# Compressed-block attention: both heads of a pair packed into one padded transpose, with the compressed values duplicated at a second partition offset

A Trainium2 kernel in Tile, reviewed for correctness before it was run.

## The reference

~~~python
import jax
import jax.numpy as jnp
from jax import lax
import numpy as np
D_MODEL = 1024
BATCH = 1
SEQ = 256
DEPTH = 2
HEAD_DIM = 64
ROPE_DIM = HEAD_DIM // 4
ROPE_THETA = 500000.0
NORM_EPS = 1e-6
ATTN_SCALE = HEAD_DIM ** -0.5
NEG_INF = -1e30
FORCE_SCORE = 1e4
Q_CHUNK = 128
A_HEADS = 6
A_WIDTH = A_HEADS * HEAD_DIM
A_PATTERNS = ((128, 1), (512, 4), (2048, 16))
A_BLOCK = 128
B_HEADS = 4
B_WIDTH = B_HEADS * HEAD_DIM
CMP_BLOCK = 32
CMP_STRIDE = 16
CMP_HIDDEN = 128
SEL_BLOCK = 64
SEL_TOP = 16
WIN_SIZE = 512
WIN_BLOCK = 128
C_HEADS = 4
C_WIDTH = C_HEADS * HEAD_DIM
MOBA_BLOCK = 256
MOBA_TOP = 3
MOBA_Q_CHUNK = 64
IN_SIZES = (A_WIDTH, A_WIDTH, A_WIDTH, A_WIDTH,
            B_WIDTH, HEAD_DIM, HEAD_DIM, HEAD_DIM, HEAD_DIM, HEAD_DIM, HEAD_DIM, 3 * B_HEADS, B_WIDTH,
            C_WIDTH, C_WIDTH, C_WIDTH, C_WIDTH,
            D_MODEL, D_MODEL, D_MODEL)
IN_WIDTH = sum(IN_SIZES)
kernel_name = 'hybrid_dilated_nsa_moba_block'
def rms_norm(x, g):
    xf = x.astype(jnp.float32)
    y = xf * lax.rsqrt(jnp.mean(xf * xf, axis=-1, keepdims=True) + NORM_EPS)
    return (y * g.astype(jnp.float32)).astype(x.dtype)
def partial_rope(x, positions):
    half = ROPE_DIM // 2
    freqs = ROPE_THETA ** (-jnp.arange(half, dtype=jnp.float32) / half)
    ang = positions.astype(jnp.float32)[..., None] * freqs
    cos = jnp.cos(ang)[:, :, None, :]
    sin = jnp.sin(ang)[:, :, None, :]
    xr = x[..., :ROPE_DIM].astype(jnp.float32)
    x1, x2 = xr[..., :half], xr[..., half:]
    rot = jnp.concatenate([x1 * cos - x2 * sin, x2 * cos + x1 * sin], axis=-1).astype(x.dtype)
    return jnp.concatenate([rot, x[..., ROPE_DIM:]], axis=-1)
def chunk_major(x, c):
    b, s = x.shape[:2]
    return x.reshape(b, s // c, c, *x.shape[2:]).swapaxes(0, 1)
def chunk_restore(y):
    n, b, c = y.shape[:3]
    return y.swapaxes(0, 1).reshape(b, n * c, *y.shape[3:])
def banded_attention(q, k, v, max_dist, blk):
    n, L, hk, g, dh = q.shape
    nb = -(-L // blk)
    pad = nb * blk - L
    n_prev = -(-max_dist // blk)
    qb = jnp.pad(q, ((0, 0), (0, pad), (0, 0), (0, 0), (0, 0))).reshape(n, nb, blk, hk, g, dh)
    def windows(t):
        tp = jnp.pad(t, ((0, 0), (n_prev * blk, pad), (0, 0), (0, 0))).reshape(n, nb + n_prev, blk, hk, dh)
        return jnp.concatenate([tp[:, o:o + nb] for o in range(n_prev + 1)], axis=2)
    kw, vw = windows(k), windows(v)
    s = jnp.einsum('nbqhgd,nbkhd->nbhgqk', qb, kw, preferred_element_type=jnp.float32) * ATTN_SCALE
    qi = jnp.arange(blk)[:, None]
    kj = jnp.arange((n_prev + 1) * blk)[None, :]
    dist = qi - kj + n_prev * blk
    kpos = (jnp.arange(nb)[:, None, None] - n_prev) * blk + kj[None]
    mask = (dist >= 0) & (dist <= max_dist) & (kpos >= 0)
    s = jnp.where(mask[None, :, None, None], s, NEG_INF)
    m = jnp.max(s, axis=-1, keepdims=True)
    e = jnp.exp(s - m)
    den = jnp.sum(e, axis=-1, keepdims=True)
    o = jnp.einsum('nbhgqk,nbkhd->nbqhgd', (e / den).astype(v.dtype), vw)
    lse = (m + jnp.log(den))[..., 0]
    o = o.reshape(n, nb * blk, hk, g, dh)[:, :L]
    lse = lse.transpose(0, 1, 4, 2, 3).reshape(n, nb * blk, hk, g)[:, :L]
    return o, lse
def dilated_mixture_attention(q, k, v):
    b, s, h, dh = q.shape
    outs, lses = [], []
    for window, dil in A_PATTERNS:
        L = s // dil
        def to_res(t):
            return t.reshape(b, L, dil, h, dh).transpose(0, 2, 1, 3, 4).reshape(b * dil, L, h, dh)
        o, lse = banded_attention(to_res(q)[:, :, :, None], to_res(k), to_res(v), window // dil, A_BLOCK)
        outs.append(o[:, :, :, 0].reshape(b, dil, L, h, dh).transpose(0, 2, 1, 3, 4).reshape(b, s, h, dh))
        lses.append(lse[..., 0].reshape(b, dil, L, h).transpose(0, 2, 1, 3).reshape(b, s, h))
    w = jax.nn.softmax(jnp.stack(lses), axis=0)
    return jnp.einsum('pbsh,pbshd->bshd', w.astype(q.dtype), jnp.stack(outs))
def nsa_attention(q, k_cmp, v_cmp, k_sel, v_sel, k_win, v_win, gates,
                  cmp_pos, ck_w1, ck_w2, cv_w1, cv_w2):
    b, s, g, dh = q.shape
    t = jnp.arange(s)
    r = CMP_BLOCK // CMP_STRIDE
    nc = s // CMP_STRIDE - r + 1
    def compress(x, w1, w2):
        xc = x.reshape(b, s // CMP_STRIDE, CMP_STRIDE, dh)
        blocks = jnp.concatenate([xc[:, o:o + nc] for o in range(r)], axis=2) + cmp_pos
        return jax.nn.silu(blocks.reshape(b, nc, CMP_BLOCK * dh) @ w1) @ w2
    kc = compress(k_cmp, ck_w1, ck_w2)
    vc = compress(v_cmp, cv_w1, cv_w2)
    s_c = jnp.einsum('bsgd,bcd->bsgc', q, kc, preferred_element_type=jnp.float32) * ATTN_SCALE
    c_start = jnp.arange(nc) * CMP_STRIDE
    c_mask = (c_start + CMP_BLOCK - 1)[None, :] <= t[:, None]
    cm = c_mask[None, :, None, :]
    p_c = jax.nn.softmax(jnp.where(cm, s_c, NEG_INF), axis=-1) * cm
    o_cmp = jnp.einsum('bsgc,bcd->bsgd', p_c.astype(vc.dtype), vc)
    ns = s // SEL_BLOCK
    j_start = jnp.arange(ns) * SEL_BLOCK
    cover = ((c_start[:, None] < j_start[None] + SEL_BLOCK) &
             (c_start[:, None] + CMP_BLOCK > j_start[None])).astype(jnp.float32)
    p_slc = jnp.einsum('bsgc,cj->bsj', p_c, cover)
    cur = t // SEL_BLOCK
    jj = jnp.arange(ns)
    valid = j_start[None, :] <= t[:, None]
    forced = (jj[None] == 0) | (jj[None] == cur[:, None]) | (jj[None] == cur[:, None] - 1)
    score = jnp.where(forced, FORCE_SCORE, jnp.where(valid, p_slc, NEG_INF))
    n_sel = min(SEL_TOP, ns)
    _, idx = lax.top_k(score, n_sel)
    sel_valid = jnp.take_along_axis(jnp.broadcast_to(valid, (b, s, ns)), idx, axis=-1)
    kb = k_sel.reshape(b, ns, SEL_BLOCK, dh)
    vb = v_sel.reshape(b, ns, SEL_BLOCK, dh)
    b_ix = jnp.arange(b)[:, None, None]
    kk = jnp.arange(SEL_BLOCK)
    def sel_chunk(args):
        qc, ic, mc, c = args
        kg = kb[b_ix, ic]
        vg = vb[b_ix, ic]
        tq = c * Q_CHUNK + jnp.arange(Q_CHUNK)
        kpos = ic[..., None] * SEL_BLOCK + kk
        msk = (kpos <= tq[None, :, None, None]) & mc[..., None]
        sc = jnp.einsum('bqgd,bqnkd->bqgnk', qc, kg, preferred_element_type=jnp.float32) * ATTN_SCALE
        sc = jnp.where(msk[:, :, None], sc, NEG_INF).reshape(b, Q_CHUNK, g, n_sel * SEL_BLOCK)
        p = jax.nn.softmax(sc, axis=-1).reshape(b, Q_CHUNK, g, n_sel, SEL_BLOCK)
        return jnp.einsum('bqgnk,bqnkd->bqgd', p.astype(vg.dtype), vg)
    nch = s // Q_CHUNK
    o_sel = chunk_restore(lax.map(sel_chunk, (chunk_major(q, Q_CHUNK), chunk_major(idx, Q_CHUNK),
                                              chunk_major(sel_valid, Q_CHUNK), jnp.arange(nch))))
    o_win, _ = banded_attention(q[:, :, None], k_win[:, :, None], v_win[:, :, None], WIN_SIZE - 1, WIN_BLOCK)
    o_win = o_win[:, :, 0]
    gs = jax.nn.sigmoid(gates.astype(jnp.float32)).astype(q.dtype)[..., None]
    return gs[:, :, 0] * o_cmp + gs[:, :, 1] * o_sel + gs[:, :, 2] * o_win
def moba_attention(q, k, v):
    b, s, h, dh = q.shape
    nblk = -(-s // MOBA_BLOCK)
    sp = nblk * MOBA_BLOCK
    padw = ((0, 0), (0, sp - s), (0, 0), (0, 0))
    q, k, v = jnp.pad(q, padw), jnp.pad(k, padw), jnp.pad(v, padw)
    t = jnp.arange(sp)
    kblk = k.reshape(b, nblk, MOBA_BLOCK, h, dh)
    vblk = v.reshape(b, nblk, MOBA_BLOCK, h, dh)
    n_top = min(MOBA_TOP, nblk - 1)
    kk = jnp.arange(MOBA_BLOCK)
    nch = sp // MOBA_Q_CHUNK
    xs = (chunk_major(q, MOBA_Q_CHUNK), jnp.arange(nch))
    if n_top > 0:
        kmean = jnp.mean(kblk.astype(jnp.float32), axis=2)
        s_blk = jnp.einsum('bshd,bnhd->bshn', q.astype(jnp.float32), kmean)
        past = (jnp.arange(nblk)[None, :] < (t // MOBA_BLOCK)[:, None])[None, :, None, :]
        _, idx = lax.top_k(jnp.where(past, s_blk, NEG_INF), n_top)
        sel_valid = jnp.take_along_axis(jnp.broadcast_to(past, s_blk.shape), idx, axis=-1)
        xs = xs + (chunk_major(idx, MOBA_Q_CHUNK), chunk_major(sel_valid, MOBA_Q_CHUNK))
    kt = kblk.transpose(0, 3, 1, 2, 4)
    vt = vblk.transpose(0, 3, 1, 2, 4)
    b_ix = jnp.arange(b)[:, None, None, None]
    h_ix = jnp.arange(h)[None, None, :, None]
    def chunk(args):
        qc, c = args[0], args[1]
        tq = c * MOBA_Q_CHUNK + jnp.arange(MOBA_Q_CHUNK)
        bo = (c * MOBA_Q_CHUNK) // MOBA_BLOCK
        k_own = lax.dynamic_index_in_dim(kblk, bo, axis=1, keepdims=False)
        v_own = lax.dynamic_index_in_dim(vblk, bo, axis=1, keepdims=False)
        s_own = jnp.einsum('bqhd,bkhd->bqhk', qc, k_own, preferred_element_type=jnp.float32) * ATTN_SCALE
        own_mask = (bo * MOBA_BLOCK + kk)[None, :] <= tq[:, None]
        s_own = jnp.where(own_mask[None, :, None, :], s_own, NEG_INF)
        if n_top == 0:
            p_own = jax.nn.softmax(s_own, axis=-1)
            return jnp.einsum('bqhk,bkhd->bqhd', p_own.astype(v_own.dtype), v_own)
        ic, mc = args[2], args[3]
        kg = kt[b_ix, h_ix, ic]
        vg = vt[b_ix, h_ix, ic]
        s_sel = jnp.einsum('bqhd,bqhnkd->bqhnk', qc, kg, preferred_element_type=jnp.float32) * ATTN_SCALE
        s_sel = jnp.where(mc[..., None], s_sel, NEG_INF).reshape(b, MOBA_Q_CHUNK, h, n_top * MOBA_BLOCK)
        p = jax.nn.softmax(jnp.concatenate([s_sel, s_own], axis=-1), axis=-1).astype(v.dtype)
        p_sel = p[..., :n_top * MOBA_BLOCK].reshape(b, MOBA_Q_CHUNK, h, n_top, MOBA_BLOCK)
        p_own = p[..., n_top * MOBA_BLOCK:]
        return (jnp.einsum('bqhnk,bqhnkd->bqhd', p_sel, vg) +
                jnp.einsum('bqhk,bkhd->bqhd', p_own, v_own))
    return chunk_restore(lax.map(chunk, xs))[:, :s]
def hybrid_layer(x, positions, norm_g, w_in, q_norm_a, k_norm_a, q_norm_b, k_norm_b, q_norm_c, k_norm_c,
                 cmp_pos, cmp_k_w1, cmp_k_w2, cmp_v_w1, cmp_v_w2, w_br_a, w_br_b, w_br_c, w_out):
    b, s, _ = x.shape
    hn = rms_norm(x, norm_g)
    proj = hn @ w_in
    points = np.cumsum(IN_SIZES)[:-1].tolist()
    (qa, ka, va, za, qb, kcb, vcb, ksb, vsb, kwb, vwb, gb, zb,
     qc, kc, vc, zc, g_a, g_b, g_c) = jnp.split(proj, points, axis=-1)
    def heads(t, n):
        return t.reshape(b, s, n, HEAD_DIM)
    def qk(t, n, g):
        return partial_rope(rms_norm(heads(t, n), g), positions)
    def single_key(t):
        return partial_rope(rms_norm(t, k_norm_b)[:, :, None], positions)[:, :, 0]
    o_a = dilated_mixture_attention(qk(qa, A_HEADS, q_norm_a), qk(ka, A_HEADS, k_norm_a), heads(va, A_HEADS))
    u_a = (o_a.reshape(b, s, A_WIDTH) * jax.nn.silu(za)) @ w_br_a
    o_b = nsa_attention(qk(qb, B_HEADS, q_norm_b), single_key(kcb), vcb, single_key(ksb), vsb,
                        single_key(kwb), vwb, gb.reshape(b, s, 3, B_HEADS),
                        cmp_pos, cmp_k_w1, cmp_k_w2, cmp_v_w1, cmp_v_w2)
    u_b = (o_b.reshape(b, s, B_WIDTH) * jax.nn.silu(zb)) @ w_br_b
    o_c = moba_attention(qk(qc, C_HEADS, q_norm_c), qk(kc, C_HEADS, k_norm_c), heads(vc, C_HEADS))
    u_c = (o_c.reshape(b, s, C_WIDTH) * jax.nn.silu(zc)) @ w_br_c
    y = jax.nn.sigmoid(g_a) * u_a + jax.nn.sigmoid(g_b) * u_b + jax.nn.sigmoid(g_c) * u_c
    return x + y @ w_out
def setup_inputs(seed: int = 0) -> dict:
    key = jax.random.key(seed)
    ks = jax.random.split(key, 20)
    def nrm(k, shape, fan_in):
        return jax.random.normal(k, shape, jnp.float32) * fan_in ** -0.5
    def gain(k, shape):
        return 1.0 + 0.05 * jax.random.normal(k, shape, jnp.float32)
    return {
        'x': jax.random.normal(ks[0], (BATCH, SEQ, D_MODEL), jnp.float32),
        'positions': jnp.broadcast_to(jnp.arange(SEQ, dtype=jnp.int32)[None, :], (BATCH, SEQ)),
        'norm_g': gain(ks[1], (DEPTH, D_MODEL)),
        'w_in': nrm(ks[2], (DEPTH, D_MODEL, IN_WIDTH), D_MODEL),
        'q_norm_a': gain(ks[3], (DEPTH, HEAD_DIM)),
        'k_norm_a': gain(ks[4], (DEPTH, HEAD_DIM)),
        'q_norm_b': gain(ks[5], (DEPTH, HEAD_DIM)),
        'k_norm_b': gain(ks[6], (DEPTH, HEAD_DIM)),
        'q_norm_c': gain(ks[7], (DEPTH, HEAD_DIM)),
        'k_norm_c': gain(ks[8], (DEPTH, HEAD_DIM)),
        'cmp_pos': 0.1 * jax.random.normal(ks[9], (DEPTH, CMP_BLOCK, HEAD_DIM), jnp.float32),
        'cmp_k_w1': nrm(ks[10], (DEPTH, CMP_BLOCK * HEAD_DIM, CMP_HIDDEN), CMP_BLOCK * HEAD_DIM),
        'cmp_k_w2': nrm(ks[11], (DEPTH, CMP_HIDDEN, HEAD_DIM), CMP_HIDDEN),
        'cmp_v_w1': nrm(ks[12], (DEPTH, CMP_BLOCK * HEAD_DIM, CMP_HIDDEN), CMP_BLOCK * HEAD_DIM),
        'cmp_v_w2': nrm(ks[13], (DEPTH, CMP_HIDDEN, HEAD_DIM), CMP_HIDDEN),
        'w_br_a': nrm(ks[14], (DEPTH, A_WIDTH, D_MODEL), A_WIDTH),
        'w_br_b': nrm(ks[15], (DEPTH, B_WIDTH, D_MODEL), B_WIDTH),
        'w_br_c': nrm(ks[16], (DEPTH, C_WIDTH, D_MODEL), C_WIDTH),
        'w_out': nrm(ks[17], (DEPTH, D_MODEL, D_MODEL), D_MODEL),
    }
def reference(x, positions, norm_g, w_in, q_norm_a, k_norm_a, q_norm_b, k_norm_b, q_norm_c, k_norm_c,
              cmp_pos, cmp_k_w1, cmp_k_w2, cmp_v_w1, cmp_v_w2, w_br_a, w_br_b, w_br_c, w_out):
    for l in range(DEPTH):
        x = hybrid_layer(x, positions, norm_g[l], w_in[l], q_norm_a[l], k_norm_a[l], q_norm_b[l], k_norm_b[l],
                         q_norm_c[l], k_norm_c[l], cmp_pos[l], cmp_k_w1[l], cmp_k_w2[l], cmp_v_w1[l],
                         cmp_v_w2[l], w_br_a[l], w_br_b[l], w_br_c[l], w_out[l])
    return x
_drawn_inputs = setup_inputs
def setup_inputs(seed=0):
    import zlib
    import numpy as np
    out = dict(_drawn_inputs(seed))
    spreads = {}
    factors = {'norm_g': 3.184,
     'q_norm_a': 8.0,
     'k_norm_a': 8.0,
     'q_norm_b': 8.0,
     'k_norm_b': 8.0,
     'q_norm_c': 8.0,
     'k_norm_c': 8.0,
     'cmp_pos': 4.378}
    for name, (base, spread) in spreads.items():
        noise = np.random.default_rng([zlib.crc32(name.encode()), seed]).standard_normal(out[name].shape)
        drawn = base * np.exp(spread * noise) if base else spread * noise
        out[name] = jnp.asarray(drawn.astype(out[name].dtype))
    for name, factor in factors.items():
        out[name] = (out[name] * factor).astype(out[name].dtype)
    return out
~~~

## The kernel before

This version passed the check below.

Parts that the change does not touch are left out, as marked.

~~~python
import math
from contextlib import ExitStack
import numpy as np
import concourse.bass as bass
import concourse.tile as tile
from concourse import mybir
from concourse._compat import with_exitstack
F32 = mybir.dt.float32
F32R = mybir.dt.float32r
I32 = mybir.dt.int32
BF16 = mybir.dt.bfloat16
AF = mybir.ActivationFunctionType
ALU = mybir.AluOpType
AX = mybir.AxisListType
PSUM = bass.MemoryType.PSUM
P = 128
S = 256
D = 1024
L = 2
KT = D // P
HD = 64
EPS = 1e-6
BIG = 1e30
NCMP = 15
QA, KA, VA, ZA = 0, 384, 768, 1152
QB, KCB, VCB, GB, ZB = 1536, 1792, 1856, 2176, 2188
QC, KC, VC, ZC = 2444, 2700, 2956, 3212
GATE = 3468
C_ID, C_MC, C_MA, C_MX, C_RV, C_END = 0, 128, 512, 896, 928, 930
F_FR, F_PI, F_GN, F_PO, F_END = 0, 16, 96, 104, 106
def const_array():
# ... lines 32 to 40 left out
    for t in range(2):
        ok = (16 * j + 31 <= t * 128 + p) & (j < NCMP)
        c[:, C_MX + 16 * t:C_MX + 16 * t + 16] = np.where(ok, 0.0, BIG)
        c[:, C_RV + t:C_RV + t + 1] = (t * 128 + p >= 31) * 0.5
    return c
def freq_array():
    f = np.float32(500000.0) ** (-np.arange(8, dtype=np.float32) / np.float32(8))
    c = np.zeros((P, F_GN), np.float32)
    c[:, :F_PI] = np.tile(f, 2)[None]
    c[:, F_PI:] = np.repeat(np.array(inv_two_pi_parts(), np.float32), 16)[None]
    return c
WO = ((0, 3), (3, 6), (6, 8))
FIRST = [("b0", 0, 0), ("b0", 0, 1)]
# ... lines 54 to 88 left out
NPART = 5
# ... lines 90 to 100 left out
def hybrid_kernel(ctx, tc, x, fst, norm_g, rowsin, gbin, cw1, cw2, wst, cst, frq, out):
    nc = tc.nc
    V, A, G, T = nc.vector, nc.scalar, nc.gpsimd, nc.tensor
    cp = ctx.enter_context(tc.tile_pool(name="cp", bufs=1))
    wp = ctx.enter_context(tc.tile_pool(name="wp", bufs=1))
    sp = ctx.enter_context(tc.tile_pool(name="sp", bufs=2))
    ps_mm = ctx.enter_context(tc.tile_pool(name="ps_mm", bufs=3, space=PSUM))
    ps_s = ctx.enter_context(tc.tile_pool(name="ps_s", bufs=2, space=PSUM))
    ps_t = ctx.enter_context(tc.tile_pool(name="ps_t", bufs=2, space=PSUM))
    ps_o = ctx.enter_context(tc.tile_pool(name="ps_o", bufs=1, space=PSUM))
    def mmps(name):
        return ps_mm.tile([P, 512], F32, tag="mm", name=name)
    def sps(name):
        return ps_s.tile([P, 512], F32, tag="s", name=name)
    def ops(name):
        return ps_o.tile([P, 512], F32, tag="o", name=name)
    def tps(name):
        return ps_t.tile([P, 512], F32, tag="t", name=name)
    ctx.enter_context(tc.manual_schedule(engines={mybir.EngineType.PE}))
    junk_w = sp.tile([P, 512], F32, tag="f2", bufs=3, name="junk_w")
    V.memset(junk_w[:, 0:P], 1.0)
    halfneg = cp.tile([P, 16], F32, name="halfneg")
    V.memset(halfneg, -0.5)
    warm = cp.tile([P, 1], F32, name="warm")
    A.activation(warm, halfneg[:, 0:1], AF.Sin)
    xr = cp.tile([P, 2, D], F32, name="xr")
    cs = cp.tile([P, C_END], F32, name="cs")
    rows = sp.tile([44, P], F32, tag="pe", bufs=6, name="rows")
    gbc = cp.tile([P, 6, L, 16], F32, name="gbc")
    xv = x.rearrange("b (t p) d -> p (b t) d", p=P)
    fq = cp.tile([P, F_END], F32, name="fq")
    nc.scalar.dma_start(out=fq, in_=frq)
    gn, posi = fq[:, F_GN:F_GN + KT], fq[:, F_PO:F_PO + 2].bitcast(I32)
    first = [sp.tile([P, 4, S + 320], F32, tag=tg, bufs=1, name=f"first{h}") for h, tg in enumerate(("yh", "gt"))]
    GQ = {"a": 0, "b": 1, "c": 2}
    GK = {"a": 3, "b": 4, "c": 5}
    ngb = {}
    def load_ngb(l):
        ngb[l] = sp.tile([P, D], F32, tag="big4", bufs=1, name=f"ngb{l}")
        nc.sync.dma_start(out=ngb[l], in_=norm_g[l].partition_broadcast(P))
    ident = cs[:, C_ID:C_ID + P]
    def behind(d, other):
        tc.add_manual_dep(d.ins, other.ins.name, mybir.DependencyInfo(
            mybir.DependencyClass.NoSync, mybir.DependencyReason.DATA), reason="order of issue")
    AFTER = {"b1": 0, "zb": 1}
    CHUNKS = {FIRST[0]: (1, 1, 2), FIRST[1]: (2, 2)}
    HALVES = ("b0", "b1", "zb", "x0", "x1", "x2", "x3")
    xdone, xturn, xmid, xadd = {}, {}, {}, {}
    class Stream:
# ... lines 150 to 159 left out
        def emit(self, i):
# ... lines 161 to 164 left out
            hi = wp.tile([P, 1536], F32R, tag="hi", bufs=5, name="hi_" + nm)
            lo = wp.tile([P, 1536], F32R, tag="lo", bufs=5, name="lo_" + nm)
# ... lines 167 to 178 left out
            raw = wp.tile([P, 1536], F32, tag="raw", bufs=3, name="raw_" + nm)
# ... lines 180 to 188 left out
        def split(self, key, hi, lo, raw):
            a = A.activation(hi, raw, AF.Copy)
            v = V.tensor_tensor(lo, raw, hi.bitcast(F32), ALU.subtract)
            if self.pre:
# ... lines 193 to 207 left out
    tb = cp.tile([P, 2, 16], F32, name="tb")
    ts = cp.tile([P, 2, 16], F32, name="ts")
    ctab = cp.tile([P, 6, L, 2, 16], F32, name="ctab")
    stab = cp.tile([P, 6, L, 2, 16], F32, name="stab")
    def rope_head():
        n = NPART * 16
        pr, rd = [sp.tile([P, 512], F32, tag="xn", bufs=3, name="rp_" + z) for z in ("pr", "rd")]
# ... lines 215 to 259 left out
    gcol = cp.tile([P, 44], F32, name="gcol")
    def gain_columns():
        for r in range(2):
            G.memset(rows[0:12, r * HD:r * HD + 16], 1.0)
        pt = tps("pt_rows")
        T.transpose(pt[:, :44], rows, ident[:44, :44])
        V.tensor_scalar(gcol[:, 0:6], pt[:, 0:6], -0.125, None, ALU.mult)
        V.tensor_copy(gcol[:, 6:44], pt[:, 6:44])
# ... lines 268 to 271 left out
    xhl = cp.tile([P, KT, 2, S], F32R, name="xhl")
    xh, xl = xhl[:, :, 0], xhl[:, :, 1]
    xstat = {}
    ones = cp.tile([P, P], F32, name="ones")
    V.memset(ones, 1.0)
    r0 = cp.tile([P, 3, 2], F32, name="r0")
    rB = cp.tile([P, S], F32, name="rB")
    pads = [cp.tile([P, 56], F32, name="pad0")]
    dg = sp.tile([P, D], F32, tag="big4", bufs=1, name="dg")
    def take_xt(k):
        xT = first[k // 4][:, k % 4, 0:S]
        A.activation(xh[:, k], xT, AF.Copy, scale=gn[:, k:k + 1])
        v = V.scalar_tensor_tensor(xl[:, k], xT, gn[:, k:k + 1], xh[:, k].bitcast(F32), ALU.mult, ALU.subtract)
        if k == 0:
            behind(v, rope[-1])
    def token_scales():
        ms = sp.tile([P, 2], F32, tag="nx_ss", name="ms0")
# ... lines 289 to 294 left out
    def token_row():
        for t in range(2):
            A.activation(dg[:, t * P:(t + 1) * P], ident, AF.Copy, scale=r0[:, 0, t:t + 1])
        pt = tps("pt_rB")
        T.matmul(pt[:, :S], ones, dg[:, :S], start=True, stop=True)
        A.activation(rB, pt[:, :S], AF.Copy)
    def square_x(l, t, h):
        if (l, t) not in xstat:
            xstat[l, t] = sp.tile([P, 2], F32, tag="nx_ss", name=f"nss{l}_{t}")
        junk = sp.tile([P, 512], F32, tag="xn", bufs=3, name=f"junk{l}_{t}_{h}")
        xmid[l] = A.activation(junk, xr[:, t, h * 512:(h + 1) * 512], AF.Square, scale=1.0 / 32, accum_out=xstat[l, t][:, h:h + 1]), None
    xns = {}
    def norm_x(l, t):
        nm = f"{l}_{t}"
        ss = xstat[l, t]
        r = sp.tile([P, 1], F32, tag="nx_r", name="nr" + nm)
        V.scalar_tensor_tensor(r, ss[:, 0:1], EPS, ss[:, 1:2], ALU.add, ALU.add)
        rstd(r, 1)
        for h in range(2):
            xns[t, h] = xn = sp.tile([P, 512], F32, tag="xn", bufs=3, name=f"xn{nm}_{h}")
            sl = slice(h * 512, (h + 1) * 512)
            xmid[l] = xmid[l][0], V.scalar_tensor_tensor(xn, xr[:, t, sl], r, ngb[l][:, sl], ALU.mult, ALU.mult)
    def turn_x(l, t):
        for h in range(2):
            pt = tps(f"ptx{l}_{t}_{h}")
            for j in range(4):
                T.transpose(pt[:, j * P:(j + 1) * P], xns[t, h][:, j * P:(j + 1) * P], ident)
            pv = pt.rearrange("p (k n) -> p k n", k=4)
            dh = xh[:, 4 * h:4 * h + 4, t * P:(t + 1) * P]
            xdone[l, t] = (
                A.activation(dh, pv, AF.Copy),
                V.tensor_tensor(xl[:, 4 * h:4 * h + 4, t * P:(t + 1) * P], pv, dh.bitcast(F32), ALU.subtract))
    def proj_tok(l, key, n, t):
# ... lines 328 to 366 left out
    def norm_rope(l, t, ps, segs, nm):
        n = sum(s[1] for s in segs)
        sq = sp.tile([P, 6, HD + 1], F32, tag="xn", bufs=3, name="sq" + nm)[:, :n]
# ... lines 370 to 372 left out
        r = sp.tile([P, 6], F32, tag="qr", name="qr" + nm)
        V.tensor_reduce(r[:, :n], sq, AX.X, ALU.add)
        rstd(r[:, :n], n)
        qn = sp.tile([P, 6, HD], F32, tag="qn", bufs=4, name="qn" + nm)
# ... lines 377 to 381 left out
        E = G
        ra = sp.tile([P, 6, 16], F32, tag="ra", bufs=1, name="ra" + nm)
        rb = sp.tile([P, 6, 16], F32, tag="rb", name="rb" + nm)
        for h0, hn, gi in segs:
            hs = slice(h0, h0 + hn)
            E.tensor_tensor(ra[:, hs], qn[:, hs, 0:16],
                            ctab[:, gi, l, t].unsqueeze(1).broadcast_to([P, hn, 16]), ALU.mult)
            for o in (0, 8):
                E.tensor_tensor(rb[:, hs, o:o + 8], qn[:, hs, 8 - o:16 - o],
                                stab[:, gi, l, t, o:o + 8].unsqueeze(1).broadcast_to([P, hn, 8]), ALU.mult)
        E.tensor_tensor(qn[:, :n, 0:16], ra[:, :n], rb[:, :n], ALU.add)
        return qn
    def plain(l, t):
        return 1.0 if l else r0[:, 0, t:t + 1]
    def half(l, t):
        return 0.5 if l else r0[:, 2, t:t + 1]
    SLS = (slice(0, 128), slice(128, 384))
    class Unit:
        def __init__(self, nm, qT, kT, vv, mask, po, prow, gate=None, first=True, last=True, pre=0, extra=None):
            self.__dict__.update(locals())
        def score(self, t):
            if t == 0:
                self.st = sps("s_" + self.nm)
            c1 = self.pre + 128
            o, n = (0, c1) if t == 0 else (c1, self.pre + 256)
            T.matmul(self.st[:, o:o + n], self.qT[:, t * P:(t + 1) * P], self.kT[:, 0:n], start=True, stop=True)
        def soft(self):
            st, nm, c1 = self.st, self.nm, self.pre + 128
            m = sp.tile([P, 2], F32, tag="m", bufs=6, name="m_" + nm)
            den = sp.tile([P, 2], F32, tag="den", bufs=6, name="den_" + nm)
            pe = sp.tile([P, 384], F32, tag="pe", bufs=6, name="pe_" + nm)
            for t, sl in enumerate(SLS):
                o = self.pre if t == 0 else c1 + self.pre
                V.tensor_tensor_reduce(pe[:, sl], st[:, o:o + 128 * (t + 1)], self.mask[:, sl], 1.0, 3e38,
                                       ALU.add, ALU.min, m[:, t:t + 1])
            if self.extra is not None:
                self.extra(st[:, 0:2 * c1].rearrange("p (t c) -> p t c", t=2)[:, :, 0:NCMP])
            for t, sl in enumerate(SLS):
                A.activation(pe[:, sl], pe[:, sl], AF.Exp, bias=m[:, t:t + 1], scale=-1.0, accum_out=den[:, t:t + 1])
            r = sp.tile([P, 2], F32, tag="r", bufs=6, name="r_" + nm)
            V.reciprocal(r, den)
            if self.gate is not None:
                V.tensor_tensor(r, r, self.gate, ALU.mult)
            for t, sl in enumerate(SLS):
                V.tensor_scalar(pe[:, sl], pe[:, sl], r[:, t:t + 1], None, ALU.mult)
            self.pe = pe
        def turn(self):
            pt = tps("pt_" + self.nm)
            for i in range(3):
                T.transpose(pt[:, i * P:(i + 1) * P], self.pe[:, i * P:(i + 1) * P], ident)
            self.pT = self.pe
            A.activation(self.pT, pt[:, :384], AF.Copy)
        def value(self, kt):
            o = self.po()[self.prow:self.prow + 64]
            if kt == 0:
                T.matmul(o[:, 0:256], self.vv(0), self.pT[:, 0:256], start=self.first, stop=False)
            else:
                T.matmul(o[:, 128:256], self.vv(1), self.pT[:, 256:384], start=False, stop=self.last)
    def pair(units):
        def scores():
            for t in range(2):
                for u in units:
                    u.score(t)
            for u in units:
                u.soft()
        def values():
            for kt in range(2):
                for u in units:
                    u.value(kt)
        return [scores] + [u.turn for u in units] + [values]
    class Agenda:
        def __init__(self):
            self.at, self.half, self.due = 0, 0, {}
        def add(self, later, f, rank=0):
            self.due.setdefault(self.at + later, []).append((rank, f))
        def step(self):
            at = self.at if self.half else self.at - 0.5
            for _, f in sorted(self.due.pop(at, []), key=lambda z: z[0]):
                f()
            self.at += self.half
            self.half = 1 - self.half
        def end(self):
            if not self.half:
                self.step()
            self.step()
    ag = Agenda()
    mC, mA = cs[:, C_MC:C_MC + 384], cs[:, C_MA:C_MA + 384]
    cw = {}
    def load_compress(l):
        w1t = sp.tile([P, 2, 16, P], F32, tag="gt", bufs=1, name=f"w1l{l}")
        w2t = sp.tile([HD, 2, 3, HD], F32, tag="w2", bufs=1, name=f"w2l{l}")
        for i in range(2):
            behind(nc.sync.dma_start(out=w1t[:, i], in_=cw1[l, :, i]), ws.dma)
        behind(nc.sync.dma_start(out=w2t, in_=cw2[l]), ws.dma)
        cw[l] = w1t, w2t
    for l in range(L):
        LN = f"l{l}"
        qTb = sp.tile([P, 2, S], F32, tag="qTb", bufs=1, name="qTb" + LN)
        kTb = sp.tile([P, 2, 16 + S], F32, tag="kTb", bufs=1, name="kTb" + LN)
        G.memset(kTb[:, 0, NCMP:16], 0.0)
        kc2 = sp.tile([P, 2, P], F32, tag="kc2", bufs=1, name="kc2" + LN)
        vb = sp.tile([P, 2, 2, HD], F32, tag="vb", bufs=1, name="vb" + LN)
        gs = sp.tile([P, 2, 3, 4], F32, tag="gs", bufs=1, name="gs" + LN)
        vct = sp.tile([NCMP, HD], F32, tag="vct", bufs=1, name="vct" + LN)
        silz = sp.tile([P, 7, S], F32, tag="silz", bufs=1, name="silz" + LN)
        if l == 0:
            pads.append(sp.tile([P, 8], F32, tag="pad1", bufs=1, name="pad1"))
        ogt = [sp.tile([P, 2, n, S], F32R, tag=tg, bufs=1, name=f"og{n}{tg}{LN}")
               for n, tg in ((3, "oga"), (2, "ogb"))]
        where = [(0, 0), (0, 1), (0, 2), (1, 0), (1, 1), (2, 0), (2, 1)]
        def b0(t, pj=None):
            pj = proj_tok(l, "b0", 320, t) if pj is None else pj
            qn = norm_rope(l, t, pj[:, :320], ((0, 4, GQ["b"]), (4, 1, GK["b"])), f"b0{LN}{t}")
            G.tensor_copy(qn[:, 5], qn[:, 4])
            def post():
                pt = tps(f"ptqb{LN}{t}")
                for h in (4, 0, 2):
                    T.transpose(pt[:, h * HD:h * HD + P], qn[:, h:h + 2], ident)
                pv = pt[:, 256:384].rearrange("p (m r) -> p m r", r=2)
                for r in range(2):
                    rs = slice(r * HD, (r + 1) * HD)
                    V.tensor_scalar(kc2[rs, 0, t * HD:(t + 1) * HD], pv[rs, :, r], gvec(GK["b"], l)[rs], None, ALU.mult)
                V.tensor_scalar(qTb[:, :, t * P:(t + 1) * P], pt[:, 0:256].rearrange("p (h n) -> p h n", h=2),
                                gvec(GQ["b"], l), None, ALU.mult)
            return post
        def b1(t, pj=None):
            pj = proj_tok(l, "b1", 332, t) if pj is None else pj
            qn = norm_rope(l, t, pj[:, :128], ((0, 2, GK["b"]),), f"b1{LN}{t}")
            G.tensor_copy(qn[:, 2:6].rearrange("p (i r) d -> p i r d", r=2),
                          qn[:, 0:2].unsqueeze(2).broadcast_to([P, 2, 2, HD]))
            A.activation(vb[:, t].rearrange("p i d -> p (i d)"), pj[:, 128:256], AF.Copy, scale=plain(l, t))
            vcd = sp.tile([P, 2, HD], F32, tag="vcd", bufs=2, name=f"vcd{LN}{t}")
            for i in range(2):
                A.activation(vcd[:, i], pj[:, 256:320], AF.Copy, scale=plain(l, t))
            A.activation(gs[:, t].rearrange("p k h -> p (k h)"), pj[:, 320:332], AF.Tanh, scale=half(l, t))
            def post():
                pt = tps(f"ptkb{LN}{t}")
                T.transpose(pt[:, 256:384], vcd.rearrange("p h d -> p (h d)"), ident)
                for i in range(2):
                    T.transpose(pt[:, i * P:(i + 1) * P], qn[:, 2 + 2 * i:4 + 2 * i], ident)
                pv = pt[:, 256:384].rearrange("p (m r) -> p m r", r=2)
                for r in range(2):
                    rs = slice(r * HD, (r + 1) * HD)
                    V.tensor_copy(kc2[rs, 1, t * HD:(t + 1) * HD], pv[rs, :, r])
                V.tensor_scalar(kTb[:, :, 16 + t * P:16 + (t + 1) * P], pt[:, 0:256].rearrange("p (h n) -> p h n", h=2),
                                gvec(GK["b"], l), None, ALU.mult)
                if t == 1:
                    V.tensor_scalar(gs, gs, 1.0, None, ALU.add)
                    V.tensor_scalar(gs[:, :, 1:3], gs[:, :, 1:3], 0.5, None, ALU.mult)
            return post
        def compress():
            hold = {}
            def blocks():
                bl = sp.tile([P, 2, 16, 16], F32, tag="big4", bufs=1, name="bl" + LN)
                pc = gcol[:, 12 + 16 * l:28 + 16 * l]
                for i in range(2):
                    src = kc2[:, i].rearrange("p (c j) -> p j c", j=8)
                    for hf in range(2):
                        V.tensor_tensor(bl[:, i, 8 * hf:8 * hf + 8, 0:NCMP], src[:, :, hf:hf + NCMP],
                                        pc[:, 8 * hf:8 * hf + 8].unsqueeze(2).broadcast_to([P, 8, NCMP]), ALU.add)
                hold["bl"] = bl
                hold["ph"] = ops("ph" + LN)
                V.memset(hold["ph"][:, 0:HD], 0.0)
            def hidden():
                w1t = cw[l][0]
                bl, ph = hold["bl"], hold["ph"]
                for j in range(16):
                    for q in range(4):
                        T.matmul(ph[32 * q:32 * q + NCMP, 0:HD], bl[:, q // 2, j, 0:NCMP],
                                 w1t[:, q // 2, j, q % 2 * HD:q % 2 * HD + HD], start=(j == 0), stop=(j == 15))
                th = sp.tile([P, HD], F32, tag="cth", bufs=1, name="cth" + LN)
                A.activation(th, ph[:, 0:HD], AF.Tanh, scale=0.5)
                V.scalar_tensor_tensor(th, th, 1.0, ph[:, 0:HD], ALU.add, ALU.mult)
                hold["hh"] = th
            def turn():
                ph = ops("pht" + LN)
                T.transpose(ph[:HD, 0:P], hold["hh"], ident)
                ht = sp.tile([HD, P], F32, tag="cht", bufs=1, name="cht" + LN)
                V.tensor_scalar(ht, ph[:HD, 0:P], 0.5, None, ALU.mult)
                hold["ht"] = ht.rearrange("p (q c) -> p q c", c=32)[:, :, 0:NCMP]
            def result():
                ht, w2t = hold["ht"], cw[l][1]
                p2 = ops("p2" + LN)
                for q in range(2):
                    T.matmul(p2[:, 0:NCMP], w2t[:, q, 0:2].rearrange("p a d -> p (a d)"), ht[:, q],
                             start=(q == 0), stop=(q == 1))
                for q in range(2):
                    T.matmul(p2[:NCMP, HD:P], ht[:, 2 + q], w2t[:, q, 2], start=(q == 0), stop=(q == 1))
                V.tensor_copy(kTb[:, 0, 0:NCMP], p2[:, 0:NCMP])
                V.tensor_copy(vct, p2[:NCMP, HD:P])
            return [blocks, hidden, turn, result]
        pcT = sp.tile([NCMP, 4, S], F32, tag="big4", bufs=1, name="pcT" + LN)
        s1s = {}
        def cmp_scores(h, sc):
            pr, hp = h // 2, h % 2
            if pr not in s1s:
                s1s[pr] = sp.tile([P, 2, 2, NCMP], F32, tag="s1", bufs=2, name=f"s1{pr}{LN}")
            V.tensor_tensor(s1s[pr][:, :, hp], sc, cs[:, C_MX:C_MX + 32].rearrange("p (t c) -> p t c", t=2)[:, :, 0:NCMP],
                            ALU.add)
        def cmp_soft(pr):
            s1 = s1s[pr]
            hs = slice(2 * pr, 2 * pr + 2)
            m1 = sp.tile([P, 2, 2], F32, tag="m1", name=f"m1{pr}{LN}")
            m1b = m1.unsqueeze(3).broadcast_to([P, 2, 2, NCMP])
            V.tensor_reduce(m1, s1, AX.X, ALU.min)
            V.tensor_tensor(s1, s1, m1b, ALU.subtract)
            A.activation(s1, s1, AF.Exp, scale=-1.0)
            V.tensor_reduce(m1, s1, AX.X, ALU.add)
            V.reciprocal(m1, m1)
            V.tensor_tensor(m1, m1, gs[:, :, 0, hs], ALU.mult)
            V.tensor_tensor(m1, m1, cs[:, C_RV:C_RV + 2].unsqueeze(2).broadcast_to([P, 2, 2]), ALU.mult)
            V.tensor_tensor(s1, s1, m1b, ALU.mult)
        def cmp_turn(pr):
            s1 = s1s[pr]
            pt = tps(f"ptc{pr}{LN}")
            for hp in range(2):
                for t in range(2):
                    T.transpose(pt[:NCMP, (2 * hp + t) * P:(2 * hp + t + 1) * P], s1[:, t, hp], ident)
            A.activation(pcT[:, 2 * pr:2 * pr + 2].rearrange("p h s -> p (h s)"), pt[:NCMP], AF.Copy)
        def qkv_tiles(br, nh, tag, size):
            al = sp.tile([P, size], F32, tag=tag, bufs=1, name=f"qkv{br}{LN}")
            n = nh // 2 * S
            qT, kT = [al[:, i * n:(i + 1) * n].rearrange("p (a s) -> p a s", s=S) for i in range(2)]
            return qT, kT, al[:, 2 * n:3 * n].rearrange("p (t c) -> p t c", t=2)
        XB = (("a", [("q", h) for h in range(6)], "a", 0, 2), ("a", [("k", h) for h in range(6)], "a", 2, 2),
              ("c", [("q", h) for h in range(4)] + [("k", 0), ("k", 1)], "a", 4, 2), ("c", [("k", 2), ("k", 3)], "c", 0, 4))
        def qk_blocks(tiles):
            first_qn = []
            def block(b, t):
                br, heads, vbr, v0, nv = XB[b]
                n = len(heads) * HD
                pj = proj_tok(l, f"x{b}", n + nv * HD, t)
                ts_ = slice(t * P, (t + 1) * P)
                qT, kT, _ = tiles[br]
                A.activation(tiles[vbr][2][:, t, v0 * HD:(v0 + nv) * HD], pj[:, n:n + nv * HD], AF.Copy, scale=plain(l, t))
                segs = []
                for ty, gi in (("q", GQ[br]), ("k", GK[br])):
                    ix = [i for i, z in enumerate(heads) if z[0] == ty]
                    if ix:
                        segs.append((ix[0], len(ix), gi))
                qn = norm_rope(l, t, pj[:, :n], segs, f"x{b}{LN}{t}")
                def post_pair():
                    if t == 0:
                        return
                    pt = tps(f"ptq{br}{b}{LN}")
                    for t_, z in ((0, first_qn[0]), (1, qn)):
                        T.transpose(pt[:, t_ * P:(t_ + 1) * P], z[:, 0:2], ident)
                    A.activation(kT[:, heads[0][1] // 2], pt[:, 0:S], AF.Copy, scale=gvec(segs[0][2], l))
                if len(heads) == 2:
                    if t == 0:
                        first_qn.append(qn)
                    return post_pair
                def post():
                    pt = tps(f"ptq{br}{b}{LN}{t}")
                    for i in range(len(heads) // 2):
                        T.transpose(pt[:, i * P:(i + 1) * P], qn[:, 2 * i:2 * i + 2], ident)
                    for h0, hn, gi in segs:
                        ty, hh_ = heads[h0]
                        dst = (qT if ty == "q" else kT)[:, hh_ // 2:(hh_ + hn) // 2, ts_]
                        A.activation(dst, pt[:, h0 * HD:(h0 + hn) * HD].rearrange("p (h n) -> p h n", n=P),
                                     AF.Copy, scale=gvec(gi, l))
                return post
            return [(lambda b=b, t=t: block(b, t)) for b in range(4) for t in range(2)]
        def z_feat(key, f, nf, i):
            pts = proj_feat(l, key, f, nf, f"pz{key}{f}{LN}")
            pz = sp.tile([P, 2 * S], F32, tag="f2", bufs=3, name=f"zs{key}{f}{LN}")[:, :nf * S]
            for j, pt in enumerate(pts):
                zj = pz[:, j * S:(j + 1) * S]
                A.activation(zj, pt[:, S:2 * S], AF.Copy)
                V.tensor_tensor(zj, pt[:, 0:S], zj, ALU.add)
            if l == 0:
                G.tensor_tensor(pz.rearrange("p (f s) -> p f s", s=S), pz.rearrange("p (f s) -> p f s", s=S),
                                rB.unsqueeze(1).broadcast_to([P, nf, S]), ALU.mult)
            tz = sp.tile([P, 2 * S], F32, tag="f2", bufs=3, name=f"tz{key}{f}{LN}")
            A.activation(tz[:, :nf * S], pz, AF.Tanh, scale=0.5)
            V.scalar_tensor_tensor(silz[:, i:i + nf].rearrange("p f s -> p (f s)"), tz[:, :nf * S], 1.0, pz,
                                   ALU.add, ALU.mult)
        def gate_tok(key, dst):
            pg = {}
            def part(i):
                wh, wl = ws.get((key, l, i))
                for t in range(2):
                    if i == 0:
                        pg[t] = mmps(f"pg{key}{t}{LN}")
                    for k in range(*WO[i]):
                        a, b = xh[:, k, t * P:(t + 1) * P], xl[:, k, t * P:(t + 1) * P]
                        w = k - WO[i][0]
                        T.matmul(pg[t], a, wh[:, w], start=(k == 0), stop=False)
                        T.matmul(pg[t], a, wl[:, w], start=False, stop=False)
                        T.matmul(pg[t], b, wh[:, w], start=False, stop=(k == KT - 1))
                    if i == 2:
                        A.activation(dst()[:, t], pg[t], AF.Tanh, scale=half(l, t))
                    if t == 0:
                        ag.step()
            return [lambda i=i: part(i) for i in range(3)]
        def finish(po, i):
            og = sp.tile([P, 2 * S], F32, tag="f2", bufs=3, name=f"og{i}{LN}")[:, :S]
            V.tensor_tensor(og, po[:, 0:S], silz[:, i], ALU.mult)
            b, k = where[i]
            A.activation(ogt[b][:, 0, k], og, AF.Copy)
            V.tensor_tensor(ogt[b][:, 1, k], og, ogt[b][:, 0, k].bitcast(F32), ALU.subtract)
        def pair_out(nm):
            hold = []
            def get():
                if not hold:
                    hold.append(ops(nm))
                return hold[0]
            return get
        def attn_b():
            out_ = []
            both = pair_out(f"pob{LN}")
            for i in (1, 0):
                for pr in range(2):
                    po = lambda pr=pr: both()[:, pr * S:(pr + 1) * S]
                    pre = 0 if i else 16
                    st = pair([Unit(f"b{h}{i}{LN}", qTb[h % 2 * HD:h % 2 * HD + HD, pr],
                                    kTb[h % 2 * HD:h % 2 * HD + HD, i, 16 - pre:], lambda kt, i=i: vb[:, kt, i], mC,
                                    po, h % 2 * HD, gate=gs[:, :, 1 + i, h], first=(i == 1 and pr == 0), last=False,
                                    pre=pre, extra=None if i else (lambda sc, h=h: cmp_scores(h, sc)))
                               for h in (2 * pr, 2 * pr + 1)])
                    if i == 0:
                        def s0(f=st[0], pr=pr):
                            f()
                            cmp_soft(pr)
                        def s2(f=st[-1], po=po, pr=pr):
                            f()
                            for hq in range(2):
                                T.matmul(po()[hq * HD:hq * HD + HD, 0:S], vct, pcT[:, 2 * pr + hq],
                                         start=False, stop=(pr == 1))
                            if pr:
                                for q in range(2):
                                    finish(both()[:, q * S:(q + 1) * S], 3 + q)
                        st = [s0] + st[1:3] + [lambda pr=pr: cmp_turn(pr), s2]
                    out_.append(st)
            return out_
        def attn(br, qkv, nh, mask, f0):
            qT, kT, vt = qkv
            out_ = []
            for pr in range(nh // 2):
                po = pair_out(f"po{br}{pr}{LN}")
                st = pair([Unit(f"{br}{h}{LN}", qT[h % 2 * HD:h % 2 * HD + HD, pr], kT[h % 2 * HD:h % 2 * HD + HD, pr],
                                lambda kt, h=h: vt[:, kt, h * HD:(h + 1) * HD], mask, po, h % 2 * HD)
                           for h in (2 * pr, 2 * pr + 1)])
                def end(f=st[-1], po=po, pr=pr):
                    f()
                    finish(po(), f0 + pr)
                out_.append(st[:-1] + [end])
            return out_
        ag.__init__()
        def piece(fill, due=None):
            post = fill()
            if post is not None:
                ag.add(due - ag.at, post)
            ag.end()
        def task(start, st, lags):
            later = start - ag.at
            ag.add(later, st[0], 3)
            for lag, f in zip(lags, st[1:]):
                ag.add(later + lag, f, 2 if f is st[-1] else 1)
        def zb():
            z_feat("zb", 0, 2, 3)
        if l == 0:
            junk = tps("junk")
            for _ in range(9):
                T.matmul(junk[:, 0:P], junk_w[:, 0:P], junk_w[:, 0:P], start=True, stop=True)
            ws.ahead = 0
            rope = rope_head()
            pjs0 = proj_both(0, "b0", 320)
            rope_tables(*rope[:-1])
            ws.upto(4)
            for o, i in ((xr, xv), (cs, cst), (gbc.rearrange("p a b c -> p (a b c)"), gbin.partition_broadcast(P)),
                         (rows, rowsin)):
                d = nc.sync.dma_start(out=o, in_=i)
                behind(d, ws.follow or ws.dma)
                ws.follow = d
            rope_products()
            token_scales()
            ws.ahead = 2
            posts0 = [b0(t, pjs0[t]) for t in range(2)]
            pjs = proj_both(0, "b1", 332)
            gain_columns()
            ag.add(3.5, lambda: [f() for f in posts0])
            ag.end()
            token_row()
            posts1 = [b1(t, pjs[t]) for t in range(2)]
            ag.add(3.5, lambda: [f() for f in posts1])
            ag.end()
            piece(zb)
        else:
            piece(lambda: b0(0), 4.5)
            ws.ahead = 0
            piece(lambda: b1(0), 5.5)
            ws.ahead = 2
            turn_x(l, 1)
            piece(lambda: b0(1), 4.5)
            piece(lambda: b1(1), 5.5)
            piece(zb)
        qkv_a = qkv_tiles("a", 6, "yh", 2304)
        qkv_c = qkv_tiles("c", 4, "yl", 2048)
        begin = 7 if l else 6
        tb_ = attn_b()
        for n_, f in zip((-1, 0, 2, 3), compress()):
            ag.add(begin + n_ - ag.at, f)
        for n_, st in zip((0, 2, 4, 6), tb_):
            task(begin + n_, st, (3, 4, 4, 6) if len(st) == 5 else (3, 3, 5))
        begin += 9
        for n_, st in enumerate(attn("a", qkv_a, 6, mA, 0) + attn("c", qkv_c, 4, mC, 5)):
            task(begin + 2 * n_, st, (2, 2, 4))
        for i, f in enumerate(qk_blocks({"a": qkv_a, "c": qkv_c})):
            piece(f, ((9, 9, 11, 11, 13, 13, 16, 16) if l else (6, 6, 8, 8, 10, 10, 12, 12))[i])
            if (l, i) == (0, 0):
                load_compress(0)
        for f in (lambda: z_feat("za", 0, 2, 0), lambda: z_feat("za", 2, 1, 2), lambda: z_feat("zc", 0, 2, 5)):
            piece(f)
        gt = sp.tile([P, 8, 512], F32, tag="gt", bufs=1, name="gt" + LN)
        ogt.append(sp.tile([P, 2, 2, S], F32R, tag="qTb", bufs=1, name=f"ogc{LN}"))
        def turn_y(yt, j, t):
            def go():
                pt = tps(f"pty{j}{t}{LN}")
                for i in range(4):
                    T.transpose(pt[:, i * P:(i + 1) * P], yt[:, i * P:(i + 1) * P], ident)
                pv = pt.rearrange("p (k n) -> p k n", k=4)
                y2 = yh[:, 4 * j:4 * j + 4, t * P:(t + 1) * P]
                A.activation(y2, pv, AF.Copy, scale=0.25)
                V.scalar_tensor_tensor(yl[:, 4 * j:4 * j + 4, t * P:(t + 1) * P], pv, 0.25, y2.bitcast(F32),
                                       ALU.mult, ALU.subtract)
            return go
# ... lines 809 to 811 left out
        def branch(b, j, t):
# ... lines 813 to 824 left out
            ut = sp.tile([P, 512], F32, tag="f2", bufs=3, name=f"ut{b}{j}{t}{LN}")
# ... lines 826 to 835 left out
        for j in range(2):
            gate("c", j)
            if yh is None:
                assert not ag.due, sorted(ag.due)
                yh = sp.tile([P, KT, S], F32R, tag="yh", bufs=1, name="yh" + LN)
                yl = sp.tile([P, KT, S], F32R, tag="yl", bufs=1, name="yl" + LN)
# ... lines 842 to 886 left out
def kernel(**inputs):
# ... lines 888 to 916 left out
    for name, v in ins.items():
        v = np.ascontiguousarray(v)
        arrays[f"in_{name}"] = v
        args.append(nc.dram_tensor(f"in_{name}", v.shape, mybir.dt.from_np(v.dtype), kind="ExternalInput").ap())
    args.append(nc.dram_tensor("out_0", (1, S, D), F32, kind="ExternalOutput").ap())
# ... lines 922 to 926 left out
~~~

## The change

The change shortens the compressed-attention path. The two heads of a pair keep their 15 probabilities in 32-wide zero-padded slots, so one 64-column transpose per token tile turns both heads at once: two transposes and a 256-column evacuation instead of four transposes and 512 columns. Head 0 then lies on partitions 0–14 of `pcT` and head 1 on 32–46. To give the second head's value matmul matching operand partitions, `result()` also computes the compressed values at partition 32 and copies them to the same rows of `vct`.

~~~diff
--- before.py
+++ after.py
@@ -481,9 +481,9 @@
         G.memset(kTb[:, 0, NCMP:16], 0.0)
         kc2 = sp.tile([P, 2, P], F32, tag="kc2", bufs=1, name="kc2" + LN)
         vb = sp.tile([P, 2, 2, HD], F32, tag="vb", bufs=1, name="vb" + LN)
         gs = sp.tile([P, 2, 3, 4], F32, tag="gs", bufs=1, name="gs" + LN)
-        vct = sp.tile([NCMP, HD], F32, tag="vct", bufs=1, name="vct" + LN)
+        vct = sp.tile([HD, HD], F32, tag="vct", bufs=1, name="vct" + LN)
         silz = sp.tile([P, 7, S], F32, tag="silz", bufs=1, name="silz" + LN)
         if l == 0:
             pads.append(sp.tile([P, 8], F32, tag="pad1", bufs=1, name="pad1"))
         ogt = [sp.tile([P, 2, n, S], F32R, tag=tg, bufs=1, name=f"og{n}{tg}{LN}")
@@ -557,30 +557,33 @@
                 ph = ops("pht" + LN)
                 T.transpose(ph[:HD, 0:P], hold["hh"], ident)
                 ht = sp.tile([HD, P], F32, tag="cht", bufs=1, name="cht" + LN)
                 V.tensor_scalar(ht, ph[:HD, 0:P], 0.5, None, ALU.mult)
-                hold["ht"] = ht.rearrange("p (q c) -> p q c", c=32)[:, :, 0:NCMP]
+                hold["ht"] = ht.rearrange("p (q c) -> p q c", c=32)
             def result():
                 ht, w2t = hold["ht"], cw[l][1]
                 p2 = ops("p2" + LN)
                 for q in range(2):
-                    T.matmul(p2[:, 0:NCMP], w2t[:, q, 0:2].rearrange("p a d -> p (a d)"), ht[:, q],
+                    T.matmul(p2[:, 0:NCMP], w2t[:, q, 0:2].rearrange("p a d -> p (a d)"), ht[:, q, 0:NCMP],
                              start=(q == 0), stop=(q == 1))
                 for q in range(2):
-                    T.matmul(p2[:NCMP, HD:P], ht[:, 2 + q], w2t[:, q, 2], start=(q == 0), stop=(q == 1))
+                    for r in (0, 32):
+                        T.matmul(p2[r:r + NCMP, HD:P], ht[:, 2 + q, 0:NCMP], w2t[:, q, 2], start=(q == 0), stop=(q == 1))
                 V.tensor_copy(kTb[:, 0, 0:NCMP], p2[:, 0:NCMP])
-                V.tensor_copy(vct, p2[:NCMP, HD:P])
+                for r in (0, 32):
+                    V.tensor_copy(vct[r:r + NCMP], p2[r:r + NCMP, HD:P])
             return [blocks, hidden, turn, result]
-        pcT = sp.tile([NCMP, 4, S], F32, tag="big4", bufs=1, name="pcT" + LN)
+        pcT = sp.tile([HD, 2, S], F32, tag="big4", bufs=1, name="pcT" + LN)
         s1s = {}
         def cmp_scores(h, sc):
             pr, hp = h // 2, h % 2
             if pr not in s1s:
-                s1s[pr] = sp.tile([P, 2, 2, NCMP], F32, tag="s1", bufs=2, name=f"s1{pr}{LN}")
-            V.tensor_tensor(s1s[pr][:, :, hp], sc, cs[:, C_MX:C_MX + 32].rearrange("p (t c) -> p t c", t=2)[:, :, 0:NCMP],
+                s1s[pr] = sp.tile([P, 2, 2, 32], F32, tag="s1", bufs=2, name=f"s1{pr}{LN}")
+                G.memset(s1s[pr], 0.0)
+            V.tensor_tensor(s1s[pr][:, :, hp, 0:NCMP], sc, cs[:, C_MX:C_MX + 32].rearrange("p (t c) -> p t c", t=2)[:, :, 0:NCMP],
                             ALU.add)
         def cmp_soft(pr):
-            s1 = s1s[pr]
+            s1 = s1s[pr][:, :, :, 0:NCMP]
             hs = slice(2 * pr, 2 * pr + 2)
             m1 = sp.tile([P, 2, 2], F32, tag="m1", name=f"m1{pr}{LN}")
             m1b = m1.unsqueeze(3).broadcast_to([P, 2, 2, NCMP])
             V.tensor_reduce(m1, s1, AX.X, ALU.min)
@@ -593,12 +596,11 @@
             V.tensor_tensor(s1, s1, m1b, ALU.mult)
         def cmp_turn(pr):
             s1 = s1s[pr]
             pt = tps(f"ptc{pr}{LN}")
-            for hp in range(2):
-                for t in range(2):
-                    T.transpose(pt[:NCMP, (2 * hp + t) * P:(2 * hp + t + 1) * P], s1[:, t, hp], ident)
-            A.activation(pcT[:, 2 * pr:2 * pr + 2].rearrange("p h s -> p (h s)"), pt[:NCMP], AF.Copy)
+            for t in range(2):
+                T.transpose(pt[:HD, t * P:(t + 1) * P], s1[:, t].rearrange("p h c -> p (h c)"), ident)
+            A.activation(pcT[:, pr], pt[:HD, 0:S], AF.Copy)
         def qkv_tiles(br, nh, tag, size):
             al = sp.tile([P, size], F32, tag=tag, bufs=1, name=f"qkv{br}{LN}")
             n = nh // 2 * S
             qT, kT = [al[:, i * n:(i + 1) * n].rearrange("p (a s) -> p a s", s=S) for i in range(2)]
@@ -705,9 +707,10 @@
                             cmp_soft(pr)
                         def s2(f=st[-1], po=po, pr=pr):
                             f()
                             for hq in range(2):
-                                T.matmul(po()[hq * HD:hq * HD + HD, 0:S], vct, pcT[:, 2 * pr + hq],
+                                T.matmul(po()[hq * HD:hq * HD + HD, 0:S], vct[32 * hq:32 * hq + NCMP],
+                                         pcT[32 * hq:32 * hq + NCMP, pr],
                                          start=False, stop=(pr == 1))
                             if pr:
                                 for q in range(2):
                                     finish(both()[:, q * S:(q + 1) * S], 3 + q)
~~~

## The check

The check is the build for the chip, then a run in the instruction-level simulator with its race detector on. The run must end, and the outputs must be finite and agree with the reference within bounds. The ways it can end:

A. it passes
B. a data race: two accesses to the same memory (SBUF, PSUM or DRAM) that nothing orders, a PSUM bank conflict among them
C. a semaphore race: a wait that different increments can meet, or an increment or clear that is not ordered with a wait and can change what the wait sees
D. deadlock or hang: instructions wait on each other for ever, whether the build finds the cycle, the simulator stops, or the run times out
E. NaN or inf turns up in an output or on the way
F. wrong values: finite, but they differ from the reference by more than the check allows
G. a read of memory that was never written or still holds another tile's data, or an access out of bounds
H. the build refuses the kernel: no space, an operand or instruction that the hardware rules do not allow, or a check of the builder such as low-precision accumulation
I. the chip stops the program with an error

## The review, before the run

**SBUF space (least trusted).** `s1` grows from 240 B (256 after 32-byte rounding) to 512 B per partition, times `bufs=2`, so +512 B. `pcT` halves, but its tag `big4` is still sized by `ngb` and `dg` at 4096 B, so nothing comes back. `vct` stays at 256 B, because extra partitions cost nothing.

Summing every visible tag:
- `cp` is about 34,944 B.
- `wp` is 13 × 6144 = 79,872 B.
- `sp` is about 97,472 B before and 97,984 B after.

The total is about 212,800 B. The Trainium skill's SBUF page leaves 224 − 16 = 208 KiB, which is 212,992 B. About 192 B remain, less any small builder constants. It fits on the visible lines, but one unseen tag or a few more constants would break it.

**Uninitialised reads.** The transpose reads all 64 columns of `s1[:, t]`.
- `G.memset(s1s[pr], 0.0)` covers the whole tile on its first use. Both heads then write columns 0–14 of their slots before `cmp_soft`, because `s0` runs both units' `soft` first.
- `cmp_soft` works on `[:, :, :, 0:NCMP]`, so the pad stays zero and cannot enter the minimum or the sum.
- `pt[:HD, 0:S]` is fully written by the two transposes before `A.activation(pcT[:, pr], ...)`.
- Rows 15–31 and 47–63 of `vct` are never written. The matmul reads only `32 * hq : 32 * hq + NCMP`, so they are never read.

**Layout.** Column `hp*32+c` of `s1[:, t]` becomes partition `hp*32+c`, and `t` selects the 128-column half. `pcT[32*hq:32*hq+NCMP, pr]` is therefore head `2*pr+hq` over 256 tokens, as before. The rearrange `p h c -> p (h c)` is contiguous (strides 32 and 1).

**PSUM groups in `p2`.** The two value groups are interleaved: q=0 at r=0, q=0 at r=32, then q=1 at each. By the Trainium skill's PSUM page, a start clears bits for the bank in the quadrants it writes. The start at r=32 therefore clears quadrant 1 and leaves quadrant 0's open sum alone. `hidden()` already interleaves four such groups at `32 * q`.

The finished `p2[:, 0:NCMP]` loses bits in quadrants 0 and 1 but not data. The old code already did this in quadrant 0 before the same `tensor_copy` to `kTb`.

**Matmul operand rules.** In `s2` both operands start at partition `32*hq` and K=15 fits one 32-row group. The output starts at `hq*HD` with 64 columns. Row position 32 is new. The shapes (K=15, M=64) and (K=64, M=15) already occurred.

**Concurrent PE tiles.** The two `s2` matmuls now use different row groups and write the same bank. Their outputs are partitions 0–63 and 64–127, in disjoint quadrants. The skill's PSUM page reports collisions for different row tiles of one tiling mode in one bank × quadrant, which does not occur here. In `result()` both copies use rows 0–63 and different column groups.

**Accumulation into `po`.** Start and stop flags and column ranges are unchanged. The compressed term still adds after `f()` has issued the value matmuls.

**Ordering and slots.** The memset and the Vector writes overlap on the same tile, so a tracked dependency orders GpSimd before Vector. `s1` has two slots and two tiles per layer. Layer 1's memset waits only for layer 0's accesses to the slot, the last of them the transposes, which precede layer 1's in the fixed PE order. It depends on no later work, so no cycle forms. `vct` and `pcT` keep their old order of first writes in their tags. The one-slot `o` PSUM tag sees the same tile sequence.

**Semaphores.** There are no manual increments or waits in the changed code, so the generated waits cover the new readers. The copy to `vct[32:47]` is a separate Vector write, which the second matmul depends on.

**Numerics.** The fp32 products and accumulation order are the same. The duplicated values come from identical operands.

Chances: A 77%, B 4%, C 1%, D 2%, E 1%, F 2%, G 2%, H 10%, I 1%.

Forecast: A

## The result

The version passed the check. It also gave the right result on a Trainium2 chip.

## Which parts matter

Each of these was run through the same check:

- the change without its part at lines 485 to 485 (from `vct = sp.tile([NCMP, HD], F32, tag="vct", bufs=1, name="vct" + LN)`) of the kernel before: was refused by the build ("IndexError: slice (Some(32), Some(47), None) for dimension 0 is out of range [0, 15] for [15, 64] /   line 738, in piece: ag.end() /   line 466, in end: self.step()")
- the change without its part at lines 566 to 573 (from `T.matmul(p2[:, 0:NCMP], w2t[:, q, 0:2].rearrange("p a d -> p (a d)"), `) of the kernel before: was refused by the build ("AssertionError: matmul output free dimension mismatch: expected 32 (rhs free dimension), but got 15 /   line 736, in piece: ag.end() /   line 466, in end: self.step()")
- the change without its part at lines 578 to 582 (from `s1s[pr] = sp.tile([P, 2, 2, NCMP], F32, tag="s1", bufs=2, name=f"s1{pr`) of the kernel before: was refused by the build ("AssertionError: matmul output partition dimension mismatch: expected 30 (lhsT free dimension), but got 64 /   line 466, in end: self.step() /   line 460, in step: f()")

## Why

The change replaces a 15-wide layout with a 32-wide slot per head, and it holds because every place that handles the slot uses the same offset.

**Layout.** `s1` is now `[P, 2, 2, 32]`. In `T.transpose(pt[:HD, t * P:(t + 1) * P], s1[:, t].rearrange("p h c -> p (h c)"), ident)` column `hp*32 + c` becomes partition `hp*32 + c`. `pcT[:, pr]` therefore holds head 0 on rows 0–14 and head 1 on rows 32–46, each over 256 tokens. `s2` reads exactly those rows, with `vct[32 * hq:32 * hq + NCMP]` and `pcT[32 * hq:32 * hq + NCMP, pr]` starting at the same partition. If one operand had stayed at row 0 while the other moved to 32, the operand partitions would no longer match (not run).

**Pad columns.** The transpose reads all 64 columns, but the scores fill only 15 of each 32. `G.memset(s1s[pr], 0.0)` runs when the pair's tile is made, before either head's score write. That overlap on one tile is what orders GpSimd before Vector. `s0` calls both units' `soft`, and so `cmp_scores` twice, before `cmp_soft(pr)`.

`cmp_soft` takes `[:, :, :, 0:NCMP]`, so the zeros never reach the minimum or the sum. A pad column reaches only its own output row, and rows 15–31 and 47–63 of `pcT` are never read. The memset thus guards against reading unwritten bytes, not against a wrong sum. Leaving out the memset alone is not run.

**`p2` groups.** With q outside and r inside, two accumulation groups are open at once in one bank. They sit at partitions 0 and 32, in different quadrants. A start clears accumulate state only in the quadrants it writes, so the start at `r = 32` leaves the open sum at row 0 alone. Had both copies been placed in one quadrant at different columns, then on the chip, by the PSUM page, the second start would have cleared the first group's bits, and that group's q=1 matmul would have overwritten its q=0 term (not run). The finished columns `p2[:, 0:NCMP]` lose state bits in quadrants 0 and 1 but not data; in the version before this happened in quadrant 0.

**`vct`.** Two Vector copies fill rows 0–14 and 32–46, and each matmul reads only its own 15 rows. The unwritten rows between them are never read.

**Space.** `s1` costs 512 B per partition more over its two slots. `big4` stays at 4096 B because of `ngb` and `dg`. The visible tags add up to about 212,800 B of about 208 KiB. The build accepted it, so it fits; the exact margin is not shown.

**The runs with a part left out.** All three were refused by the build over shapes.
- With the old `vct`, the slice 32–47 falls outside 15 rows ("slice (Some(32), Some(47), None) for dimension 0 is out of range [0, 15] for [15, 64]").
- With the old matmuls in `result()` (that run also put back the old copy to `vct` and the old `pcT` tile), `ht[:, q]` is 32 wide, because `hold["ht"]` is no longer cut to `NCMP`. The output has 15 columns ("expected 32 (rhs free dimension), but got 15").
- With the old `s1`, the packed transpose yields 30 rows, not 64 ("expected 30 (lhsT free dimension), but got 64").

These runs show that the parts depend on one another's shapes. None of them tests the memset, the quadrant choice or the ordering by itself. No timing is shown, so whether fewer transposes saved time is open.

## On a chip

The version also gave the right result on a Trainium2 chip, so correctness there is shown for that run. Nothing shown says whether the simulator models two matmuls from different row groups that write one bank; `s2` now issues such a pair, into disjoint quadrants (partitions 0–63 and 64–127). The skill page about PSUM that the review cites reports the collision as measured for one bank and quadrant, but it also quotes a vendor guide by which different row tiles may not access one bank at the same time. Whether the two matmuls overlapped in time in the chip run is not shown.

## The review in hindsight

The forecast of A was right. The deciding step was following one index, `hp*32+c`, from the score write through the transpose to both operands of `s2`. It was joined by the check that the start at `r=32` clears only quadrant 1.

The review ranked SBUF space as the place of least trust and worked out a margin of about 192 B. The sum agrees with the visible tile shapes, and the build confirmed that the kernel fits. The 10% kept for H was reasonable with so small a margin.

One point was left unsaid. The review closed the unwritten rows of `vct` by showing that they are never read, but it did not say the same of the pad rows of `pcT`. With that step added, the memset is seen not to guard against a wrong sum.

## What to carry to other kernels

When a tile is padded so that two items share one transpose, follow a single offset through every producer, slice and consumer. The runs here with one part left out were all refused over a shape that no longer agreed. Check separately that the pad is written before any instruction reads the full width, and that reductions still take only the valid columns. When a result is duplicated in one PSUM bank with interleaved accumulation groups, check that no two open groups that each begin with a start share a 32-partition quadrant, because a start clears the accumulate state of that bank in every quadrant it writes. Check separately whether matmuls from different row groups can write that bank at the same time.
